# A change to a kernel

A Trainium2 kernel in raw Bass. Each change is traced through the code before it is run; then its result is given, and at the end why.

## The inputs

From the reference program:

~~~python
D_MODEL = 1024
BATCH = 1
SEQ = 256
DEPTH = 2
N_META = 16
CHUNK = 128
PAD = CHUNK
ROPE_THETA = 10000.0
EPS = 1e-6
LB_FLOOR = 1e-30
RET_HEADS = 4
RET_DK = 128
RET_DV = 256
HG_HEADS = 8
HG_DK = 128
HG_DV = 128
DA_HEADS = 8
DA_DH = 64
DA_DV = 2 * DA_DH
N_BRANCH = 3
BRANCH_WIDTH = 1024
D_FF = 2816
CONV_W = 3
Q_BLOCK = 128
MASK_VALUE = -1e30
RET_QK_W = RET_HEADS * RET_DK
RET_V_W = RET_HEADS * RET_DV
HG_K_W = HG_HEADS * HG_DK
HG_V_W = HG_HEADS * HG_DV
DA_QK_W = DA_HEADS * 2 * DA_DH
DA_V_W = DA_HEADS * DA_DV
IN_SPLITS = (RET_QK_W, RET_QK_W, RET_V_W, RET_V_W, HG_K_W, HG_K_W, HG_V_W, HG_V_W, DA_QK_W, DA_QK_W, DA_V_W, N_BRANCH * D_MODEL)
IN_WIDTH = sum(IN_SPLITS)
F32 = jnp.float32
N_EVEN = (DEPTH + 1) // 2
N_ODD = DEPTH // 2
MEM_LEN = 256
NORM_EPS = 1e-6
MLA_HEADS = 8
MLA_NOPE = 64
MLA_ROPE = 32
MLA_QK = MLA_NOPE + MLA_ROPE
MLA_V = 64
MLA_Q_RANK = 384
MLA_KV_RANK = 256
ROPE_BASE = 10000.0
RW_HEADS = 8
RW_HEAD = 64
RW_DIM = RW_HEADS * RW_HEAD
def setup_inputs(seed=0):
    out = dict(first_inputs(seed))
    for name, value in second_inputs(seed + 1).items():
        if name != "x":
            out[name + "_2"] = value
    return out
def setup_inputs(seed=0):
    import zlib
    import numpy as np
    out = dict(_drawn_inputs(seed))
    spreads = {}
    factors = {'da_subln_g': 2.749,
     'ffn_conv_b': 3.36,
     'mla_q_norm_2': 6.647,
     'mla_kv_norm_2': 3.754,
     'mla_q_hnorm_2': 7.172,
     'mla_k_hnorm_2': 7.194,
     'rw_a0_2': 2.961,
     'rw_ln_b_2': 6.118,
     'ssm_conv_b_2': 3.108,
     'xa_norm_x_2': 7.274,
     'xa_norm_mem_2': 5.133,
     'xa_q_hnorm_2': 8.0,
     'xa_k_hnorm_2': 6.944}
    for name, (base, spread) in spreads.items():
        noise = np.random.default_rng([zlib.crc32(name.encode()), seed]).standard_normal(out[name].shape)
        drawn = base * np.exp(spread * noise) if base else spread * noise
        out[name] = __import__('jax').numpy.asarray(drawn.astype(out[name].dtype))
    for name, factor in factors.items():
        out[name] = (out[name] * factor).astype(out[name].dtype)
    return out
~~~

## The kernel

This version passes the check below. Parts that the changes do not touch are left out, as marked.

~~~python
import math
from contextlib import ExitStack
import numpy as np
import concourse.bass as bass
from concourse import mybir
F32 = mybir.dt.float32
F32R = mybir.dt.float32r
I32 = mybir.dt.int32
U8 = mybir.dt.uint8
ALU = mybir.AluOpType
ACT = mybir.ActivationFunctionType
X = mybir.AxisListType.X
P = 128
NT = 272
NM = 16
PW = 25300
NS = 256
# ... lines 18 to 21 left out
def vec_plan():
# ... lines 23 to 30 left out
    at, plan = 0, {}
    for n, w in names:
        plan[n] = (at, w)
# ... lines 34 to 37 left out
MASKS = 17
def const_plan():
    at, plan = 0, {}
    for n, w in CONSTS:
        plan[n] = (at, w)
# ... lines 43 to 46 left out
def w_in_plan():
    at, plan = 0, {}
    for n, w in W_IN:
        plan[n] = at
        at += w
    return plan
class Points:
# ... lines 54 to 69 left out
    def sig(self, name, *points):
        return self.up(name, 1, points)
    def landed(self, name, *points):
        return self.up(name, 16, points)
    def last(self, name):
        return self.sem(name), self.n[name]
    def at(self, *point):
        return self.value[point] if self.counted else (None, 1)
# ... lines 78 to 131 left out
class Proj:
    def __init__(self, name, W, KT, c0, cn, j0, n, x, kind, **aux):
        self.name, self.W, self.KT, self.c0, self.cn, self.j0 = name, W, KT, c0, cn, j0
# ... lines 135 to 137 left out
def bc(ap, n):
    return ap.unsqueeze(len(ap.shape)).broadcast_to(list(ap.shape) + [n])
def build(nc, A, out_ap):
    with ExitStack() as ctx:
        program(nc, A, out_ap, ctx)
def program(nc, A, out_ap, ctx):
# ... lines 144 to 146 left out
    sig, at, last, landed = points.sig, points.at, points.last, points.landed
    NRAW, NHL = 4, 4
    raw = [sb(f"raw{i}", [P, 1024]) for i in range(NRAW)]
    WH = [sb(f"wh{i}", [P, 1024], F32R) for i in range(NHL)]
    WL = [sb(f"wl{i}", [P, 1024], F32R) for i in range(NHL)]
    with nc.sbuf_tensor("xh", [P, 8, NT], F32R) as XH, nc.sbuf_tensor("xl", [P, 8, NT], F32R) as XL:
# ... lines 153 to 155 left out
    plan, nv = vec_plan()
    vec = sb("vec", [P, nv])
    cplan, ncst = const_plan()
    cst = sb("cst", [P, ncst])
    msk = sb("msk", [P, MASKS, P], U8)
    sm = sb("sm", [P, 64])
    TB = sb("tb", [P, 2, NT])
    lam_in = TB[:, :, :].rearrange("p a b -> p (a b)")[:, 0:512]
# ... lines 164 to 168 left out
    with nc.sbuf_tensor("pool", [P, PW], F32) as POOL:
        pass
    with nc.sbuf_tensor("to8704", [P, 8704], F32), nc.sbuf_tensor("dh0", [P, 1, NT], F32R) as DH0:
        pass
    with nc.sbuf_tensor("to14464", [P, 14464], F32), nc.sbuf_tensor("dh1", [P, 3, NT], F32R) as DH1:
        pass
    with nc.sbuf_tensor("to24064", [P, 24064], F32), nc.sbuf_tensor("dh2", [P, 4, NT], F32R) as DH2:
        pass
    with nc.sbuf_tensor("to15360", [P, 15360], F32), nc.sbuf_tensor("dor", [P, 8, NT], F32R) as DOR, \
            nc.sbuf_tensor("rgr", [P, 8, NT], F32R) as RGR:
        pass
    with nc.sbuf_tensor("to14336", [P, 14336], F32), nc.sbuf_tensor("u2h", [P, 8, NS], F32R) as U2H, \
            nc.sbuf_tensor("u2l", [P, 8, NS], F32R) as U2L:
        pass
    with nc.sbuf_tensor("hidh", [P, 22, NT], F32R) as HIDH, nc.sbuf_tensor("hidl", [P, 22, NT], F32R) as HIDL:
        pass
    with nc.sbuf_tensor("to8192", [P, 8192], F32), nc.sbuf_tensor("sgh", [P, 8, NS], F32R) as SGH:
        pass
    with nc.sbuf_tensor("to19584", [P, 19584], F32), nc.sbuf_tensor("sgl", [P, 8, NS], F32R) as SGL, \
            nc.sbuf_tensor("cumr", [P, 384], F32R) as CUMR, nc.sbuf_tensor("idr", [P, P], F32R) as IDR_, \
            nc.sbuf_tensor("ngr", [P, P], F32R) as NGR_, nc.sbuf_tensor("selr", [P, 32], F32R) as SELR:
# ... lines 190 to 192 left out
    def pv(at_, shape, parts=P):
        n = int(np.prod(shape))
        assert at_ + n <= PW, (at_, shape)
        v = POOL[0:parts, at_:at_ + n]
# ... lines 197 to 201 left out
    def C(n, a=0, b=None):
        at_, w = cplan[n]
        return cst[:, at_ + a:at_ + (w if b is None else b)]
    def vc(n, j=0, rows=(0, P)):
        at_, _ = plan[n]
        return vec[rows[0]:rows[1], at_ + j:at_ + j + 1]
# ... lines 208 to 227 left out
    def act(E, o, i, f, scale=1.0, bias=0.0, acc=None):
        use(E, f)
        if acc is None:
            return E.e.activation(o, i, f, bias=bias, scale=scale)
        return E.e.activation(o, i, f, bias=bias, scale=scale, accum_out=acc)
    PIECES = []
    def plan_project(E, p):
        for k0, kn in p.chunks:
            for a in range(0, p.cn, P):
                PIECES.append((p.W[:, k0:k0 + kn, p.c0 + a:p.c0 + a + P], kn, 4 if p.aux.get("dense") else 2))
        return iter(())
    def sp_project(E, p):
        e = E.e
        for _ in range(len(p.chunks) * len(p.js)):
# ... lines 242 to 244 left out
            e.dma_start(piece_views(g)[0], PIECES[g][0]).then_inc(*landed(f"raw{g % NRAW}", ("raw", g)))
        return iter(())
    def piece_views(g):
        n = PIECES[g][1] * P
        return [x[g % m][:, 0:n].rearrange("p (k c) -> p k c", c=P) for x, m in ((raw, NRAW), (WH, NHL), (WL, NHL))]
    def a_split(E, g):
        if g >= len(PIECES):
            return
        src, hi, lo = piece_views(g)
        E.e.wait_ge(*at("raw", g))
        if g >= NHL:
            E.e.wait_ge(*at("mm", g - NHL))
        E.e.activation(hi, src, ACT.Copy).then_inc(*sig("weight_hi", ("hi", g)))
    def g_split(E, g):
        if g >= len(PIECES):
            return
        src, hi, lo = piece_views(g)
        E.e.wait_ge(*at("hi", g))
        _, kn, part = PIECES[g]
        for k in range(0, kn, part):
            ks = range(k, min(k + part, kn))
            s = slice(ks[0], ks[-1] + 1)
# ... lines 267 to 274 stand in the diff
    def operand(E, p, k):
        if p.x == "hid":
            return HIDH[:, k, 0:p.n], HIDL[:, k, 0:p.n]
        if p.x == "u1":
            return DOR[:, k, 0:p.n], RGR[:, k, 0:p.n]
        if p.x == "u2":
            return U2H[:, k, 0:p.n], U2L[:, k, 0:p.n]
# ... lines 282 to 307 left out
    def pe_project(E, p):
# ... lines 309 to 349 left out
    def a_project(E, p):
        rr = E.many(p)
        for k0, kn in p.chunks:
            for mi in range(len(p.js)):
                g, r = E.piece(), rr[mi] if rr else E.banks(1)[0]
                a_split(E, g + NHL - 1)
# ... lines 356 to 363 left out
    def g_project(E, p):
        rr = E.many(p)
        for k0, kn in p.chunks:
            for mi in range(len(p.js)):
                g, r = E.piece(), rr[mi] if rr else E.banks(1)[0]
                g_split(E, g + NHL - 1)
# ... lines 370 to 377 left out
    def linear(E, name, W, KT, c0, cn, x, n, kind, bg=None, rate=0.0, j0=0, **aux):
        Wv = W.rearrange("(k p) c -> p k c", p=P)
        for a in range(0, cn, 256):
            p = Proj(name, Wv, KT, c0 + a, min(256, cn - a), j0 + a // P, n, x, kind, **aux)
            E.run(E.part["project"](E, p), bg, rate)
# ... lines 383 to 387 left out
    def v_scaled(E, p, j, r, g, dst, *names):
        E.e.wait_ge(*at("mm", g))
        E.e.wait_ge(*at("rs", E.nid))
        E.e.tensor_tensor(dst, banks[r % 3][:, 0:p.n], rs[:, 1, 0:p.n], MLT).then_inc(*sig("out_v", ("out", r), *names))
    def a_copy(E, p, j, r, g):
        if p.aux.get("scaled"):
            return
        if (j - p.aux.get("first", 0)) % 2 == 0:
            free_first(E.e, p, j)
            E.e.wait_ge(*at("mm", g))
            E.e.activation(p.aux["dst"][:, j, :], banks[r % 3][:, 0:p.n], ACT.Copy).then_inc(
# ... lines 399 to 408 left out
    def a_tm(E, p, j, r, g):
        E.turn = (a_turned, p, j)
        if j % 2 == 0:
# ... lines 412 to 414 left out
            E.e.activation(TB[:, 0, 0:p.n], banks[r % 3][:, 0:p.n], ACT.Copy).then_inc(
                *sig("out_a", ("out", r), ("staged", p.name, j)))
    def v_tm(E, p, j, r, g):
        E.turn = (v_turned, p, j)
# ... lines 419 to 425 left out
        E.turn = (pe_turn, p, j)
    def g_tm(E, p, j, r, g):
        E.turn = (g_turned,)
# ... lines 429 to 438 left out
    def a_turned(E, p, j):
        r = E.banks(1)[0]
        if j % 2:
# ... lines 442 to 445 left out
            for i, (t0, tn) in enumerate(p.aux["toks"]):
                m = E.e.activation(p.aux["dst"][0:tn, i, j * P:(j + 1) * P], banks[r % 3][0:tn, i * P:(i + 1) * P],
                                   ACT.Copy)
# ... lines 449 to 461 left out
        e, (perm, cc, ss, scale) = E.e, p.aux["rope"]
# ... lines 463 to 469 left out
        E.turn = (v_roped, p, j, r)
# ... lines 471 to 477 left out
        E.turn = (pe_roped, p, j)
# ... lines 479 to 487 left out
    def gain(name, k):
        return lbt[:, 4, k:k + 1] if name == "both" else vc(name, k)
    def U_of(which):
        return {"u1": (DOR, RGR), "u2": (U2H, U2L), "x": (XH, XL)}[which]
    def square_slot(k):
        return BX[:, 0 if k == 0 else 1 + (k - 1) % 3, :]
    def a_made(E, src, k, n, gname, which):
        e = E.e
        e.activation(U_of(which)[0][:, k, 0:n], src[:, k, :], ACT.Copy, scale=gain(gname, k)).then_inc(
            *sig("u_hi", ("uh", E.nid, k)))
        if k >= 4:
            e.wait_ge(*at("acc", E.nid, k - 3))
        e.activation(square_slot(k)[:, 0:n], src[:, k, :], ACT.Square).then_inc(*sig("norm_sq", ("sq", E.nid, k)))
        if gname == "both":
            if k >= 2:
                e.wait_ge(*at("acc2", k - 1))
            e.activation(TB[:, min(k, 1), 0:n], src[:, k, :], ACT.Square, scale=vc("nfin", k)).then_inc(
                *sig("norm_sq", ("sq2", k)))
    def v_made(E, src, k, n, gname, which):
        e, (hi, lo) = E.e, U_of(which)
        e.wait_ge(*at("uh", E.nid, k))
        e.scalar_tensor_tensor(out=lo[:, k, 0:n], in0=src[:, k, :], scalar=gain(gname, k), in1=hi[:, k, 0:n].bitcast(F32),
                               op0=MLT, op1=SUB).then_inc(*sig("u_lo", ("xl", f"u{E.nid}", k)))
    def v_summed(E, k, n, gname):
        e = E.e
        if k > 0:
            e.wait_ge(*at("sq", E.nid, k))
            own(E, "norm_acc")
            e.tensor_tensor(BX[:, 0, 0:n], BX[:, 0, 0:n], square_slot(k)[:, 0:n], ADD).then_inc(
                *sig("norm_acc", ("acc", E.nid, k)))
            if gname == "both":
                e.wait_ge(*at("sq2", k))
                own(E, "norm_acc2")
                e.tensor_tensor(TB[:, 0, 0:n], TB[:, 0, 0:n], TB[:, 1, 0:n], ADD).then_inc(
                    *sig("norm_acc2", ("acc2", k)))
    def a_res(E, p, j, r, g):
        if p.aux["src"] is not None:
            E.e.wait_ge(*at("h", E.nid, j))
            if j == 0 and p.aux["which"] == "u1":
                E.e.wait_ge(*at("mm", E.g - 1))
            a_made(E, p.aux["src"], j, p.aux["nn"], *p.aux["next"], p.aux["which"])
    def v_res(E, p, j, r, g):
        x = p.aux["add"][:, j, 0:p.n]
        E.e.wait_ge(*at("mm", g))
        E.e.tensor_tensor(x, x, banks[place(p, j, r)][:, 0:p.n], ADD).then_inc(*sig("residual", ("out", r), ("h", E.nid, j)))
        if p.aux["src"] is not None:
            n, gname = p.aux["nn"], p.aux["next"][0]
            if j:
                v_made(E, p.aux["src"], j - 1, n, gname, p.aux["which"])
            behind = 1 if gname == "both" else 2
            v_summed(E, j - behind, n, gname)
            if j == 7:
                v_made(E, p.aux["src"], 7, n, gname, p.aux["which"])
                for i in range(8 - behind, 8):
                    v_summed(E, i, n, gname)
    V_EVAC["res"], A_EVAC["res"] = v_res, a_res
# ... lines 544 to 560 stand in the diff
            mm(e, banks[6][:, 0:n], ones, TB[:, 0, 0:n], True, True).then_inc(*sig("norm_sum", ("nsum2",)))
        yield
    def a_root(E, dst, x, n, *points):
        act(E, dst, x, ACT.Ln, scale=1.0 / 1024, bias=EPS6).then_inc(*sig("norm_rs"))
        E.e.wait_ge(*last("norm_rs"))
        act(E, dst, dst, ACT.Exp, scale=-0.5).then_inc(*sig("norm_rs", *points))
    def a_scale(E, src, n, gname):
        e = E.e
        e.wait_ge(*at("nsum", E.nid))
        if E.nid == 0:
            e.wait_ge(*at("eps"))
        if gname == "both":
# ... lines 573 to 575 left out
        else:
            a_root(E, rs[:, 1, 0:n], banks[7][:, 0:n], n, ("rs", E.nid))
        yield
        if gname in UNSCALED:
            return
        yield
        for k in range(0, 8, 2):
            for i in (k, k + 1):
                e.wait_ge(*at("nx", E.ep, i))
                e.activation(XH[:, i, 0:n], BX[:, i % 4, 0:n], ACT.Copy).then_inc(*sig("x_hi", ("xh", E.ep, i)))
            yield
    def v_scale(E, src, n, gname):
        e = E.e
        if gname == "both":
# ... lines 590 to 595 left out
            e.tensor_tensor(rs[:, 1, 0:n], rs[:, 1, 0:n], rs[:, 0, 0:n], MLT).then_inc(*sig("second", ("rs", E.nid)))
# ... lines 597 to 605 left out
        if gname in UNSCALED:
            return
        e.wait_ge(*at("rs", E.nid))
        for k in range(0, 12, 2):
# ... lines 610 to 614 left out
            if k < 8:
                if k >= 4:
                    e.wait_ge(*last("x_lo_v"))
                for i in (k, k + 1):
                    e.scalar_tensor_tensor(out=BX[:, i % 4, 0:n], in0=src[:, i, :], scalar=vc(gname, i), in1=rs[:, 1, 0:n],
                                           op0=MLT, op1=MLT).then_inc(*sig("norm_x", ("nx", E.ep, i)))
            yield
    def a_halves(E, src, n, after):
# ... lines 623 to 626 left out
        for k in range(0, 2 * hk, hk):
            e.activation(XH[:, k:k + hk, 0:n], src[:, k:k + hk, :], ACT.Copy).then_inc(*sig("x_hi", ("xh", E.ep, k)))
    def v_halves(E, src, n, after):
        e, hk = E.e, src.shape[1] // 2
        for k in range(0, 2 * hk, hk):
            e.wait_ge(*at("xh", E.ep, k))
            e.tensor_tensor(XL[:, k:k + hk, 0:n], src[:, k:k + hk, :], XH[:, k:k + hk, 0:n].bitcast(F32), SUB).then_inc(
# ... lines 634 to 644 stand in the diff
        e.wait_ge(*last("eps"))
        e.memset(EPS6, 1e-6)
        e.memset(EPSL, 64e-5)
# ... lines 648 to 655 stand in the diff
        e.wait_ge(*last(name))
        act(E, tmp, tmp, ACT.Exp, scale=-1.0).then_inc(*sig(name))
        e.wait_ge(*last(name))
        act(E, tmp, tmp, ACT.Ln, bias=ONE).then_inc(*sig(name, key))
    def a_sigm(E, x, scale, name, key):
        e = E.e
        act(E, x, x, ACT.Exp, scale=-scale).then_inc(*sig(name))
        e.wait_ge(*last(name))
        act(E, x, x, ACT.Ln, bias=ONE[0:x.shape[0]]).then_inc(*sig(name))
        e.wait_ge(*last(name))
        act(E, x, x, ACT.Exp, scale=-1.0).then_inc(*sig(name, key))
    LA = float(np.log(np.float32(1e-30)))
    def v_scalars(E):
        e = E.e
        e.wait_ge(*at("in2"))
        e.tensor_copy(msk[:, :, :], POOL[:, 12288:12288 + MASKS * P].rearrange("p (a b) -> p a b", b=P)).then_inc(
# ... lines 672 to 678 stand in the diff
        e.wait_ge(*at("sc", "l1"))
        e.scalar_tensor_tensor(out=lbt[:, 1, :], in0=lbt[:, 0, :], scalar=0.0, in1=lbt[:, 5, :], op0=MIN,
                               op1=SUB).then_inc(*sig("sc_v", ("sc", "m1")))
        yield
        e.wait_ge(*last("sc_v"))
        e.tensor_scalar(lbt[:, 1, :], lbt[:, 1, :], LA, None, MAX).then_inc(*sig("sc_v"))
        e.wait_ge(*at("sc", "l2"))
# ... lines 686 to 691 left out
        for li in range(2):
# ... lines 693 to 695 left out
            for j, dstc in ((0, a), (1, b)):
                q = o + 128 * j
                e.tensor_tensor(lam_in[:, q:q + 64], lam_in[:, q:q + 64], lam_in[:, q + 64:q + 128], MLT).then_inc(
                    *sig("sc_v"))
                e.wait_ge(*last("sc_v"))
                e.tensor_reduce(dstc, lam_in[:, q:q + 64], X, ADD).then_inc(*sig("sc_v", ("lamdot", li, j)))
# ... lines 702 to 706 left out
            e.tensor_scalar(sm[:, 8 * li + 3:8 * li + 4], vc(f"sg{li}"), 1.0 - init, None, MLT).then_inc(
                *sig("sc_v", ("lam", li)))
# ... lines 709 to 744 left out
    def v_hgrn_prep(E, li):
# ... lines 746 to 770 left out
        def sums(hp):
# ... lines 772 to 775 left out
            for i in range(2):
                m = e.tensor_tensor_scan(f[:, i, :], ONE.broadcast_to([P, NT]), T1[:, i, :], 0.0, MLT, ADD)
# ... lines 778 to 909 left out
    def a_hgrn(E, li):
# ... lines 911 to 915 left out
        def far(n, half, lv):
            if lv == 7:
# ... lines 918 to 920 left out
                e.activation(AT12, banks[6][:, :].rearrange("p (h q) -> p h q", q=P), ACT.Copy).then_inc(
# ... lines 922 to 929 left out
        for u in range(HG_STEPS):
# ... lines 931 to 946 left out
            if hh is not None:
# ... lines 948 to 950 left out
                e.activation(BX[:, 2 + hh % 2, 0:NT], hg_banks(hh)[0][:, 0:NT], ACT.Square).then_inc(
                    *sig("hg_sq", ("hg_sq", li, hh)))
            yield
    def pe_hgrn(E, li):
# ... lines 955 to 1043 left out
        def __init__(self, name, heads, maps, q, k, v, qtiles, ktiles, causal, probs, turned, row, bk, st0, lam=None,
                     ready=(), vready=()):
# ... lines 1046 to 1116 left out
    def v_att(E, a, values):
        e = E.e
        for u in range(len(a.units) + 1):
            if u < len(a.units):
# ... lines 1121 to 1135 left out
                if a.maps == 2:
                    e.tensor_scalar(st[0:nq, 6:7], st[0:nq, 5:6], a.lam[0:nq], None, MLT).then_inc(*sig("at_v"))
# ... lines 1138 to 1169 left out
    def a_att(E, a, values):
        e = E.e
        for u in range(len(a.units) + 1):
            if u < len(a.units):
# ... lines 1174 to 1177 left out
                for m_, b in enumerate(a.score_banks(u)):
# ... lines 1179 to 1181 left out
                    act(E, pb[0:nq, m_, 0:nk], banks[b][0:nq, 0:nk], ACT.Exp, bias=st[0:nq, m_:m_ + 1],
                        acc=st[0:nq, 2 + m_:3 + m_]).then_inc(*sig("at_exp", ("at_exp", a.name, u, m_)))
                yield
            if u:
# ... lines 1186 to 1197 left out
                if qi == len(a.qtiles) - 1:
                    if values == "norm":
# ... lines 1200 to 1202 left out
                        e.activation(BX[:, 2, 0:NT], banks[a.bk[3 + hh % 2]][:, 0:NT], ACT.Square).then_inc(
# ... lines 1204 to 1213 left out
                    else:
# ... lines 1215 to 1217 left out
                        e.activation(a.dst(hh), banks[a.bk[3 + hh % 2]][r0:r0 + a.v(0, 0).shape[1], 0:a.nq_all],
                                     ACT.Copy).then_inc(*sig("at_out_a", ("at_out", a.name, hh)))
    def diff(li):
        a = Att(f"da{li}", 8, 2, lambda hh, m_: DQ[64 * m_:64 * m_ + 64, hh, :], lambda hh, m_: DK[64 * m_:64 * m_ + 64, hh, :],
# ... lines 1222 to 1224 left out
                lam=sm[:, 8 * li + 2:8 * li + 3], ready=[(f"dq{li}", 7), (f"dk{li}", 7), ("hg_bh", li, 7)],
                vready=[(f"dv{li}", 6), (f"dv{li}", 7)])
        a.gain = sm[:, 8 * li + 3:8 * li + 4]
        return a
    def pe_diff(E, li):
# ... lines 1230 to 1237 left out
    def v_diff(E, li):
        E.e.wait_ge(*at("lam", li))
# ... lines 1240 to 1247 left out
    def pe_ret(E, li):
# ... lines 1249 to 1303 left out
    def a_ret(E, li):
        e = E.e
        for u in range(RT_STEPS):
            hh = rt_head(u, 3)
            if hh is not None:
                if hh == 0:
                    e.wait_ge(*at("gated", li))
                for e2 in range(2):
                    e.wait_ge(*at("rt_o", li, hh, e2))
                    e.activation(RO[:, 2 * hh + e2, :], banks[(7, 3)[e2]][:, 0:NT], ACT.Copy).then_inc(
# ... lines 1314 to 1316 left out
                for e2 in range(2):
                    e.wait_ge(*at("rt_copy", li, hh, e2))
                    e.activation(BX[:, 2 + e2, 0:NT], RO[:, 2 * hh + e2, :], ACT.Square).then_inc(
# ... lines 1320 to 1329 left out
    def a_gates(E, li):
# ... lines 1331 to 1334 left out
        act(E, RO, HGR, ACT.Sigmoid).then_inc(*sig("gates", ("hg_gate", li)))
        yield
        for j in (16, 8, 0):
            for jj in (j + 6, j + 7):
                e.wait_ge(*at(f"mg{li}", jj))
            act(E, MG[:, j:j + 8, :], MG[:, j:j + 8, :], ACT.Sigmoid).then_inc(*sig("gates", ("gates", li, j // 8)))
# ... lines 1341 to 1353 left out
    def other_gates(E, li):
        for _ in range(4):
            yield
    def v_branch(E, p, j, r, g):
# ... lines 1358 to 1360 left out
        if j == 0:
            e.wait_ge(*at("gates", p.aux["li"], n_))
# ... lines 1363 to 1372 left out
    def a_split_do(E, li):
        e = E.e
        e.wait_ge(*at("at_out", f"da{li}", 7))
        for a, b, hi in DH:
            e.activation(hi[:, :, :], DO[:, a:b, :], ACT.Copy).then_inc(*sig("br_hi", ("do_hi", li, a)))
# ... lines 1378 to 1387 left out
    def other_split(E, li):
        for _ in range(5):
            yield
    def a_split_bh(E, li):
# ... lines 1392 to 1394 left out
        for a in (0, 4):
            e.activation(XH[:, a:a + 4, :], BH[:, a:a + 4, :], ACT.Copy).then_inc(*sig("br_hi", ("bh_hi", li, a)))
# ... lines 1397 to 1402 left out
    def a_split_rg(E, li):
        e = E.e
        e.wait_ge(*at("mm", E.do_done))
        for a in (0, 4):
            e.wait_ge(*at("rgated", li, a // 4))
            e.activation(DOR[:, a:a + 4, :], RG[:, a:a + 4, :], ACT.Copy).then_inc(*sig("br_hi", ("rg_hi", li, a)))
# ... lines 1409 to 1422 left out
    def a_sum_hi(E, p, j):
# ... lines 1424 to 1427 left out
        e.activation(XH[:, j, :], YB[:, j, :], ACT.Copy).then_inc(*sig("br_hi", ("yb_hi", li, j)))
# ... lines 1429 to 1487 left out
        E.rest = [("sig", j)]
    def a_glu_rest(E, name):
        e = E.e
        for what, j in E.rest:
# ... lines 1492 to 1497 left out
            else:
                e.wait_ge(*at("hid", name, j))
                slot = FT[:, CV_[q], :] if E.conv else FT[:, 2 + j % 4, 0:NS]
                e.activation(HIDH[:, j, 0:slot.shape[1]], slot, ACT.Copy).then_inc(*sig("hid_hi", ("hh", name, j)))
        E.rest = []
# ... lines 1503 to 1510 left out
        E.lo = []
# ... lines 1512 to 1521 left out
        E.rest = []
# ... lines 1523 to 1525 left out
        E.rest = [("sig", j)]
# ... lines 1527 to 1532 left out
        E.rest = [("part", j)]
# ... lines 1534 to 1541 left out
        E.rest = [("part", j)]
# ... lines 1543 to 1550 left out
    def v_gate(E, p, j, r, g):
# ... lines 1552 to 1554 left out
        if j == 0:
            e.wait_ge(*at("rs", E.nid))
            e.tensor_tensor(rs[:, 0, 0:NS], rs[:, 1, 0:NS], rs[:, 1, 0:NS], MLT).then_inc(*sig("out_v", ("rs2", E.nid)))
        e.tensor_tensor(x, o, rs[:, 1, 0:NS], MLT).then_inc(*sig("out_v", ("scaled", p.name, j)))
        e.wait_ge(*at("rs2", E.nid))
# ... lines 1560 to 1568 left out
        E.rest = [("part", j)]
# ... lines 1570 to 1578 left out
        E.rest = [("part", j)]
    A_EVAC["gate"], V_EVAC["gate"], A_EVAC["val"], V_EVAC["val"] = a_gate, v_gate, a_val, v_val
    def glu(E, name, W, n, conv, halfway=None):
        Wv = W.rearrange("(k p) c -> p k c", p=P)
        E.rest, E.lo, E.conv = [], [], conv is not None
# ... lines 1584 to 1603 left out
    def a_second(E):
        e = E.e
        e.dma_start(MEM, A["mem"].rearrange("p (k t) -> p k t", t=NS)).then_inc(*landed("mem"))
        e.dma_start(POSI, A["pos"].broadcast_to([96, NS])).then_inc(*landed("mem", ("mem",)))
        for dst_, src_ in ((UKV, A["mla_w_ukv"].rearrange("(k p) c -> p k c", p=P)),
                           (LW[0:64, 0:512], A["rw_w2"]), (LW[64:128, 0:512], A["rw_a2"]), (LW[:, 512:1024], A["rw_g2"])):
            e.dma_start(dst_, src_).then_inc(*landed("small"))
        e.wait_ge(*at("gains"))
    def a_queries(E):
        e = E.e
        e.wait_ge(*at("lo_done", "f1", HID // P - 1))
        e.dma_start(UQ, A["mla_w_uq"].rearrange("(k p) c -> p k c", p=P)).then_inc(*landed("small", ("small",)))
    def v_second(E):
        c0 = plan["scw"][0]
# ... lines 1618 to 1620 left out
        c0 = plan["sgn"][0]
        E.e.tensor_scalar(vec[:, c0:c0 + 16], vec[:, c0:c0 + 16], 0.5, None, MLT).then_inc(*sig("second", ("halved",)))
        p0, p1 = plan["nfin"][0], plan["evn"][0]
        E.e.tensor_tensor(lbt[:, 4, :], vec[:, p0:p0 + 8], vec[:, p1:p1 + 8], MLT).then_inc(*sig("second", ("gains",)))
# ... lines 1625 to 1658 left out
    def a_side(E):
# ... lines 1660 to 1666 left out
        act(E, C3[:, :], C3[:, :], ACT.Square).then_inc(*sig("side_a", ("sines",)))
# ... lines 1668 to 1670 left out
        for k in range(8):
            act(E, SQM[:, k, :], MEM[:, k, :], ACT.Square).then_inc(*sig("side_a", ("mem_sq", k)))
# ... lines 1673 to 1704 left out
    def a_mem_x(E, i):
# ... lines 1706 to 1708 left out
        for k in range(8):
            e.activation(XH[:, k, 0:NS], MEM[:, k, :], ACT.Copy, scale=vc(f"xm{i}", k)).then_inc(
                *sig("x_hi", ("xh", E.ep, k)))
    def a_sq1(E, x, name, key, after):
# ... lines 1713 to 1715 left out
        E.e.activation(BX[0:x.shape[0], 2, 0:n], x, ACT.Square).then_inc(*sig(name, key))
    def a_rs1(E, bank, rows, n, feat, name, key, slot=0):
# ... lines 1718 to 1720 left out
        act(E, x, x, ACT.Exp, scale=-0.5).then_inc(*sig(name, key))
# ... lines 1722 to 1798 left out
    def a_x_square(E, i, hh):
# ... lines 1800 to 1803 left out
        e.activation(BX[:, 2 + hh % 2, 0:NS], Q_[:, hh, :], ACT.Square).then_inc(*sig("cross_a", ("qn_sq", i, hh)))
# ... lines 1805 to 1817 left out
        act(E, x, x, ACT.Exp, scale=-0.5).then_inc(*sig("cross_a", ("qn_rs", i, hh)))
    def v_x_norm(E, i, hh):
        E.e.wait_ge(*at("qn_rs", i, hh))
        E.e.scalar_tensor_tensor(out=Q_[:, hh, :], in0=Q_[:, hh, :], scalar=vc(f"xq{i}"), in1=TB[:, hh % 2, 0:NS], op0=MLT,
                                 op1=MLT).then_inc(*sig("cross_v", ("qn", i, hh)))
# ... lines 1823 to 1862 left out
    def a_x_turned(E, i, hh):
# ... lines 1864 to 1866 left out
        E.e.activation(XTW[hh % 2], two(5), ACT.Copy).then_inc(*sig("cross_a", ("x_turned", i, hh)))
# ... lines 1868 to 1878 left out
    def a_x_hi(E, i, hh):
        E.e.wait_ge(*at("x_o", i, hh))
        E.e.activation(XH[:, hh, 0:NS], banks[6][:, 0:NS], ACT.Copy).then_inc(*sig("x_hi", ("xh", f"xo{i}", hh)))
# ... lines 1882 to 1919 left out
    def a_latent(E):
        e = E.e
        for i, (a0, kn, gn, feat) in enumerate(LATENT):
# ... lines 1923 to 1926 left out
            for k in range(kn):
                e.wait_ge(*at("lat", a0 + k))
                e.activation(BX[:, k, 0:NS], CL[:, a0 + k, :], ACT.Square).then_inc(*sig("cn_sq", ("cn_sq", i, k)))
# ... lines 1930 to 1990 left out
    def a_heads(E):
        for hh in range(8):
            E.e.wait_ge(*at("uk", hh))
            E.e.activation(KH[0:64, hh, :], banks[5 + hh % 2][0:64, 0:NS], ACT.Copy).then_inc(*sig("heads_a", ("kh", hh)))
            yield
        for ti in range(2):
            E.e.wait_ge(*at("uv", ti))
            E.e.activation(VH[:, ti, :], banks[3 + ti][:, :], ACT.Copy).then_inc(*sig("heads_a", ("vh", ti)))
            yield
    def a_mla_prep(E, buf):
        e = E.e
        for hh in range(8):
# ... lines 2003 to 2008 left out
            e.activation(BX[0:96, 2 + buf, 0:NS], x, ACT.Square).then_inc(*sig("mp_sq", ("mp_sq", buf, hh)))
# ... lines 2010 to 2170 left out
    def a_rw_prep(E):
# ... lines 2172 to 2184 left out
        for q in range(2):
            yield
            e.wait_ge(*at("lora", 2, q))
            e.activation(GG[:, 2 * q:2 * q + 2, :], pairs(7), ACT.Copy).then_inc(*sig("rw_a", ("gg", q)))
            yield
        e.wait_ge(*at("kk"))
        act(E, KSQ, KK, ACT.Square).then_inc(*sig("rw_a", ("kk_sq",)))
# ... lines 2192 to 2197 left out
        act(E, TMP, TMP, ACT.Ln, scale=float(2 ** 20)).then_inc(*sig("rw_a"))
        e.wait_ge(*last("rw_a"))
        act(E, TMP, TMP, ACT.Exp, scale=-0.5, bias=E20).then_inc(*sig("rw_a", ("kk_rs",)))
# ... lines 2201 to 2205 left out
        before = None
# ... lines 2207 to 2275 left out
    def a_yy(E, c, lv):
        for q in range(2):
# ... lines 2278 to 2280 left out
            E.e.activation(YY[:, 4 * q:4 * q + 4, :], fours(3 + q), ACT.Copy).then_inc(*sig("rw_a", ("yy", c, lv, q)))
# ... lines 2282 to 2339 left out
    def a_solve(E, c):
# ... lines 2341 to 2343 left out
        E.e.activation(UU, banks[c][:, :], ACT.Copy).then_inc(*sig("rw_a", ("uu", c)))
# ... lines 2345 to 2380 left out
    def a_out(E, c):
        E.e.wait_ge(*at("yo_s", c))
        E.e.activation(YO[:, :, c * P:(c + 1) * P], fours(0), ACT.Copy).then_inc(*sig("rw_a", ("yo", c)))
# ... lines 2384 to 2392 left out
        for i, src in enumerate((BT, KT_)):
# ... lines 2394 to 2521 left out
    def a_rw_main(E):
# ... lines 2523 to 2525 left out
        for c in range(2):
            e.wait_ge(*at("vt_t", c))
            e.activation(VT[:, c, :], banks[c][:, :], ACT.Copy).then_inc(*sig("rw_a", ("vt", c)))
        for i in range(2):
            e.wait_ge(*at("tk_t", i))
            e.activation(TK_[:, i, :], banks[(2, 7)[i]][:, :], ACT.Copy).then_inc(*sig("rw_a", ("tk", i)))
# ... lines 2532 to 2546 left out
        act(E, BX[:, :, 0:NS], YO, ACT.Square).then_inc(*sig("rw_a", ("var_sq",)))
# ... lines 2548 to 2551 left out
        act(E, T2_, T2_, ACT.Exp, scale=-0.5).then_inc(*sig("rw_a", ("var",)))
# ... lines 2553 to 2583 left out
        act(E, DT, DT, ACT.Exp, scale=-1.0).then_inc(*sig("dt_s"))
    def a_dt_log(E):
        E.e.wait_ge(*last("dt_s"))
        act(E, DT, DT, ACT.Ln, bias=ONE[0:32]).then_inc(*sig("dt_s", ("dt_l",)))
        act(E, sm[0:32, 52:53], vc("sal", 0, (0, 32)), ACT.Exp).then_inc(*sig("dt_s", ("dt_a",)))
    def v_dt_sum(E):
# ... lines 2590 to 2597 left out
        e.tensor_tensor_scan(CUM, ONE[0:32].broadcast_to([32, NS]), CUM, 0.0, MLT, ADD).then_inc(*sig("dt_v", ("dt",)))
# ... lines 2599 to 2612 left out
    def a_dt_halves(E):
# ... lines 2614 to 2616 left out
        e.activation(CUR[0:32, NS:384], CUM[:, P:NS], ACT.Copy).then_inc(*sig("cum_hi", ("cum_hi",)))
# ... lines 2618 to 2623 left out
    def a_ssd_consts(E):
# ... lines 2625 to 2628 left out
        e.activation(SEL[32:64], ident[32:64, 32:64], ACT.Copy).then_inc(*sig("ssd_consts", ("ssd_consts",)))
# ... lines 2630 to 2636 left out
        E.e.scalar_tensor_tensor(out=Z[:, 0:4, :], in0=XC[:, 12:16, :], scalar=1.0, in1=Z[:, 0:4, :], op0=ADD,
                                 op1=MLT).then_inc(*sig("z_gate", ("z_first",)))
# ... lines 2639 to 2713 left out
        E.late = []
# ... lines 2715 to 2770 left out
    def a_ssd_kept(E, g):
        E.e.wait_ge(*at("cb_s", g, 1))
        E.e.activation(CB[:, g, NS:384], banks[6][:, 0:P], ACT.Copy).then_inc(*sig("cb_a", ("cb", g, 1)))
# ... lines 2774 to 2780 left out
        E.last_turn = j
# ... lines 2782 to 2788 left out
    def a_ssd_turned(E, j):
        if j % 2:
            E.e.wait_ge(*at("xtk_s", j))
            E.e.activation(XTK[:, :, j * P:(j + 1) * P], banks[7][:, 0:NS].rearrange("p (a b) -> p a b", a=2),
                           ACT.Copy).then_inc(*sig("xtk_a", ("xtk", j)))
    def pe_ssd_row(E, hh):
# ... lines 2795 to 2801 left out
        mm(e, B[:, 0:384], SEL[:, hh:hh + 1].broadcast_to([64, P]), CUR, True, False)
# ... lines 2803 to 2836 left out
        E.e.scalar_tensor_tensor(out=XC[:, j, :], in0=XC[:, j, :], scalar=vc("sd", j), in1=banks[5 + j % 2][:, 0:NS],
                                 op0=MLT, op1=ADD).then_inc(*sig("ssd_y", ("ssd_y", j)))
# ... lines 2839 to 2842 left out
    def a_ssd_square(E, j):
        E.e.wait_ge(*at("gz", j))
        E.e.activation(Z[:, j, :], XC[:, j, :], ACT.Square).then_inc(*sig("gq", ("gq", j)))
# ... lines 2846 to 2882 left out
        E.totals = [g]
# ... lines 2884 to 2902 left out
    def a_gn_hi(E, k):
        E.e.wait_ge(*at("gn", k))
        if k == 8:
            E.e.wait_ge(*at("mm", E.z_end))
        E.e.activation(sg_halves(k)[0], XC[:, k:k + 2, :], ACT.Copy).then_inc(*sig("x_hi", ("xh", "sg", k)))
    def v_gn_lo(E, k):
        hi, lo = sg_halves(k)
        E.e.wait_ge(*at("xh", "sg", k))
# ... lines 2911 to 2919 stand in the diff
        E.settle()
        E.ep += 1
        E.side = E.bg("scale", src, n, gname)
    def res(E, name, W, KT, x, n, add, src, nn, following, which, **aux):
        E.nid += 1
        E.do("table")
        linear(E, name, W, KT, 0, 1024, x, n, "res", add=add, src=src, nn=nn, next=(following,), which=which, **aux)
# ... lines 2927 to 2929 left out
    def cross(E, i):
        norm(E, hs_, NS, f"xn{i}")
        E.got, E.heads, E.live = 0, 0, []
        bg = E.bg("cross", i, [[3, 9]])
        linear(E, f"xq{i}", A["xa_wq"][i], 8, 0, 512, "u2", NS, "cq", bg, 1.25, dst=Q_, made=f"u{E.nid}")
# ... lines 2935 to 2937 left out
        res(E, f"xo{i}", A["xa_wo"][i], 4, "x", NS, hs_, hs_, NS, f"fn{i}", "u2", made=f"xo{i}", early=3)
    def memory_kv(E, i, K_, V_, bg, rate):
        E.ep += 1
        E.do("mem_x", i)
        linear(E, f"mk{i}", A["xa_wkv"][i], 8, 0, 512, "x", NS, "copy", bg, rate, dst=K_)
        linear(E, f"mv{i}", A["xa_wkv"][i], 8, 512, 512, "x", NS, "tm", bg, rate, dst=V_, toks=TK2, tiles=4)
    def ffn(E, i):
        norm(E, hs_, NS, f"fn{i}")
        glu(E, f"g{i}", A["ffn_w13"][i], NS, None)
        res(E, f"fo{i}", A["ffn_w2"][i], 22, "hid", NS, hs_, None if i else hs_, NS, "odn", "u2", dense=True)
    def walk(E):
        E.do("begin")
        E.do("prime")
        E.do("all_made", h, NT, "nm0", "u1")
        norm(E, h, NT, "nm0")
        for li in range(2):
            def w_in(name, kind, bg=None, rate=0.0, **aux):
                linear(E, f"{name}{li}", A["w_in"][li], 8, AT_IN[name], dict(W_IN)[name], "x", NT, kind, bg, rate, **aux)
            bg = E.bg("scalars") if li == 0 else None
            linear(E, f"hf{li}", A["w_in"][li], 8, AT_IN["hf"], 1024, "u1", NT, "copy", bg, 0.25, dst=HK, scaled=True,
                   made=f"u{E.nid}")
# ... lines 2959 to 2964 left out
            bg = E.bg("hgrn", li)
# ... lines 2966 to 2971 left out
            bg = E.bg("diff", li)
# ... lines 2973 to 2978 left out
            bg = chain(E.bg("split_do", li), E.bg("gates", li), E.bg("ret", li), E.bg("rgate", li), E.bg("split_rg", li))
            w_in("rg", "copy", bg, 0.4, dst=RG)
            E.do("split_bh", li)
            linear(E, f"br{li}2", A["w_branch"][li, 2], 8, 0, 1024, "do", NT, "branch", bg, 0.4, branch=2, base=True, li=li,
                   made=f"do{li}")
            E.do_done = E.g - 1
            linear(E, f"br{li}1", A["w_branch"][li, 1], 8, 0, 1024, "x", NT, "branch", bg, 0.4, branch=1, base=False, li=li,
# ... lines 2986 to 2988 left out
            linear(E, f"br{li}0", A["w_branch"][li, 0], 8, 0, 1024, "rg", NT, "branch", branch=0, base=False, li=li,
                   made=f"rg{li}")
            E.settle()
            res(E, f"wo{li}", A["w_out"][li], 8, "x", NT, h, h, NT, f"nf{li}", "u1", made=f"yb{li}")
            norm(E, h, NT, f"nf{li}")
            glu(E, f"f{li}", A["w_ffn_in"][li], NT, (f"cw{li}", f"cb{li}"), "second" if li else None)
            if li == 0:
                res(E, f"fl{li}", A["w_ffn_out"][li], 22, "hid", NT, h, h, NT, "nm1", "u1", dense=True)
                norm(E, h, NT, "nm1")
        res(E, "fl1", A["w_ffn_out"][1], 22, "hid", NT, h, hs_, NS, "both", "x", dense=True)
        E.do("queries")
        norm(E, hs_, NS, "both")
        WI = A["ev_w_in"]
        E.got = 0
        bg = chain(E.bg("side"), E.bg("shift"))
        made = f"u{E.nid}"
# ... lines 3005 to 3020 left out
        res(E, "evo", A["ev_w_out"], 8, "x", NS, hs_, hs_, NS, "xn0", "u2")
        cross(E, 0)
        ffn(E, 0)
        norm(E, hs_, NS, "odn")
        WO = A["od_w_in"]
        linear(E, "z", WO, 8, 0, 512, "u2", NS, "copy", dst=Z, scaled=True, made=f"u{E.nid}")
        linear(E, "dt", WO, 8, 5024, 128, "u2", NS, "dt", made=f"u{E.nid}")
        bg = E.bg("ssd_steps")
        linear(E, "bc", WO, 8, 4096, 512, "u2", NS, "xbc", bg, 0.5, j0=16, scaled=True, made=f"u{E.nid}")
# ... lines 3030 to 3036 left out
        E.z_end = E.g - 1
        drain(bg)
        bg = E.bg("ssd_norm", 2, 3)
        E.nid += 1
        E.do("table")
        E.run(E.part["project"](E, Proj("odo", A["od_w_out"].rearrange("(k p) c -> p k c", p=P), 16, 0, 1024, 0, NS, "sg",
                                        "res", made="sg", wide=True, add=hs_, src=hs_, nn=NS, next=("xn1",), which="u2")),
              bg, 1.0)
        drain(bg)
        cross(E, 1)
        ffn(E, 1)
# ... lines 3048 to 3054 stand in the diff
          "late": pe_late, "ssd": ssd, "ssd_norm": ssd_norm, "ssd_scores": pe_ssd_scores, "ssd_turn": pe_ssd_turn,
          "ssd_row": pe_ssd_row, "ssd_values": pe_ssd_values, "gn_total": pe_gn_total}
    V = {"project": v_project, "begin": v_begin, "scale": v_scale, "all_made": v_all_made, "halves": v_halves, "scalars": v_scalars,
         "hgrn_prep": v_hgrn_prep, "hgrn": v_hgrn, "diff": v_diff, "ret": v_ret, "gates": v_gates, "rgate": v_rgate, "split_do": v_split_do, "split_bh": v_split_bh, "split_rg": v_split_rg,
         "glu_end": v_glu_end, "gains": v_second, "side": v_side, "mem_x": v_mem_x, "latent": v_latent, "heads": v_heads,
         "mla": v_mla, "key_norm": v_key_norm, "rw_prep": v_rw_prep, "rw_gaps": v_rw_gaps, "rw_main": v_rw_main, "shift": v_shift, "cross": cross_heads, "x_norm": v_x_norm,
         "x_max": v_x_max, "x_prob": v_x_prob, "x_lo": v_x_lo, "ssd_steps": ssd_steps, "dt_sum": v_dt_sum,
# ... lines 3062 to 3064 left out
    AC = {"project": a_project, "begin": a_begin, "prime": a_prime, "scale": a_scale, "all_made": a_all_made, "table": a_table, "second": a_second, "queries": a_queries, "halves": a_halves,
          "scalars": a_scalars, "hgrn_prep": a_hgrn_prep, "hgrn": a_hgrn, "diff": a_diff, "ret": a_ret, "gates": a_gates,
          "rgate": a_rgate, "split_do": a_split_do, "split_bh": a_split_bh, "split_rg": a_split_rg, "glu_end": a_glu_end, "side": a_side, "mem_x": a_mem_x, "latent": a_latent,
# ... lines 3068 to 3073 left out
    GP = {"project": g_project, "prime": g_prime, "hgrn_prep": g_hgrn_prep, "rw_main": g_rw_main, "move_kv": g_move_kv,
          "back_kv": g_back_kv}
    walk(Lane("plan", Counting(), PLAN))
    for part in (SP, PE, V, AC, GP):
        walk(Lane("count", Counting(), part))
    points.counted, points.n = True, {}
    with nc.Block() as block:
# ... lines 3081 to 3084 left out
        def _(e):
            walk(Lane("pe", e, PE))
# ... lines 3087 to 3095 left out
def constants():
    plan, total = const_plan()
    c = np.zeros((P, total), np.float32)
    def put(name, a):
        a = np.asarray(a, np.float32)
        at, w = plan[name]
# ... lines 3102 to 3134 left out
    m = np.zeros((P, MASKS, P), np.float32)
# ... lines 3136 to 3144 left out
    return c, m.reshape(P, MASKS * P)
def kernel(**inputs):
# ... lines 3147 to 3149 left out
    I = {k: np.asarray(v) for k, v in inputs.items()}
    vplan, nv = vec_plan()
    vec = np.zeros((P, nv), np.float32)
    def put(name, a):
        a = np.asarray(a)
        at, w = vplan[name]
        a = a.reshape(-1, P) if a.size % P == 0 else a.reshape(1, -1)
        vec[0:a.shape[1], at:at + a.shape[0]] = a.T
# ... lines 3158 to 3170 left out
    for name, src in (("evn", "ev_norm_2"), ("qn", "mla_q_norm_2"), ("kvn", "mla_kv_norm_2"), ("qh", "mla_q_hnorm_2"),
                      ("kh", "mla_k_hnorm_2"), ("mu", "rw_mu_2"), ("w0", "rw_w0_2"), ("a0", "rw_a0_2"),
                      ("kk", "rw_k_k_2"), ("ka", "rw_k_a_2"), ("rk", "rw_r_k_2"), ("lng", "rw_ln_g_2"),
                      ("lnb", "rw_ln_b_2"), ("odn", "od_norm_2"), ("scb", "ssm_conv_b_2"), ("sdt", "ssm_dt_bias_2"),
                      ("sal", "ssm_a_log_2"), ("sgn", "ssm_gnorm_2")):
# ... lines 3176 to 3178 left out
    cst, masks = constants()
    def fold(a):
        return a.T.reshape(8, P, -1).transpose(1, 0, 2).reshape(P, -1)
    arrays = {
        "h0": fold(np.concatenate([I["meta"], I["x"][0]], 0)), "mem": fold(I["mem_2"][0]), "pos": I["positions_2"].reshape(1, NS), "vecs": vec,
        "consts": cst, "masks": masks, "lam": np.ascontiguousarray(I["da_lambda"].reshape(1, 512)),
# ... lines 3185 to 3192 left out
    sent, A = {}, {}
    for name, a in arrays.items():
        a = np.ascontiguousarray(a)
        sent[f"in_{name}"] = a
        A[name] = nc.dram_tensor(f"in_{name}", a.shape, _mybir.dt.from_np(a.dtype), kind="ExternalInput").ap()
# ... lines 3198 to 3202 left out
~~~

## The check

Each version is built for the chip and then run in the instruction-level simulator with its race detector on. The run must end, and the outputs must be finite and agree with the reference within bounds. A version can fail by a data race, a semaphore race, a deadlock, NaN or inf, wrong values, a read of memory that it has not written, or a refusal by the build. The simulator fills memory that was never written with NaN and refuses most reads of bytes that still belong to an earlier tile.

## Change 1, to the kernel above

~~~diff
--- before.py
+++ after.py
@@ -267,8 +267,8 @@
             E.e.tensor_tensor(lo[:, s, :], src[:, s, :], hi[:, s, :].bitcast(F32), SUB).then_inc(
                 *sig("weight_lo", *[("lo", g, i) for i in ks]))
     def a_prime(E):
-        for g in range(NHL - 1):
-            a_split(E, g)
+        a_table(E)
+        a_split(E, 0)
     def g_prime(E):
         for g in range(NHL - 1):
             g_split(E, g)
@@ -544,17 +544,34 @@
     def a_table(E):
         use(E, ACT.Ln)
     def a_all_made(E, src, n, gname, which):
-        E.e.wait_ge(*at("in"))
+        e = E.e
         for k in range(8):
-            a_made(E, src, k, n, gname, which)
+            if k % 4 == 0:
+                e.wait_ge(*at("in", k // 4))
+            e.activation(U_of(which)[0][:, k, 0:n], src[:, k, :], ACT.Copy, scale=gain(gname, k)).then_inc(
+                *sig("u_hi", ("uh", E.nid, k)))
+        e.dma_start(cst[:, :], A["consts"]).then_inc(*landed("in_c", ("in_c",)))
+        a_split(E, 1)
+        c0 = plan["nm0"][0]
+        assert c0 == 0
+        e.dma_start(vec[:, 8:], A["vecs"][:, 8:]).then_inc(*landed("in2"))
+        e.dma_start(lam_in, A["lam"].broadcast_to([P, 512])).then_inc(*landed("in2"))
+        e.dma_start(POOL[:, 12288:12288 + MASKS * P], A["masks"]).then_inc(*landed("in2", ("in2",)))
+        a_split(E, 2)
+        for k in range(8):
+            if k >= 4:
+                e.wait_ge(*at("acc", E.nid, k - 3))
+            e.activation(square_slot(k)[:, 0:n], src[:, k, :], ACT.Square).then_inc(*sig("norm_sq", ("sq", E.nid, k)))
     def v_all_made(E, src, n, gname, which):
         for k in range(8):
             v_made(E, src, k, n, gname, which)
-            v_summed(E, k - 1, n, gname)
-        v_summed(E, 7, n, gname)
+        for k in range(8):
+            v_summed(E, k, n, gname)
     def pe_scale(E, src, n, gname):
         e = E.e
         e.wait_ge(*at("acc", E.nid, 7))
+        if E.nid == 0:
+            e.wait_ge(*at("in_c"))
         mm(e, banks[7][:, 0:n], ones, BX[:, 0, 0:n], True, True).then_inc(*sig("norm_sum", ("nsum", E.nid)))
         if gname == "both":
             e.wait_ge(*at("acc2", 7))
@@ -634,11 +651,11 @@
                 *sig("x_lo_v", *[("xl", E.ep, kk) for kk in range(k, k + hk)]))
     def a_begin(E):
         e = E.e
-        e.dma_start(h[:, :, :], A["h0"].rearrange("p (k t) -> p k t", t=NT)).then_inc(*landed("in"))
-        e.dma_start(vec[:, :], A["vecs"]).then_inc(*landed("in"))
-        e.dma_start(cst[:, :], A["consts"]).then_inc(*landed("in", ("in",)))
-        e.dma_start(POOL[:, 12288:12288 + MASKS * P], A["masks"]).then_inc(*landed("in2"))
-        e.dma_start(lam_in, A["lam"].broadcast_to([P, 512])).then_inc(*landed("in2", ("in2",)))
+        c0 = plan["nm0"][0]
+        e.dma_start(vec[:, c0:c0 + 8], A["vecs"][:, c0:c0 + 8]).then_inc(*landed("in"))
+        h0 = A["h0"].rearrange("p (k t) -> p k t", t=NT)
+        e.dma_start(h[:, 0:4, :], h0[:, 0:4, :]).then_inc(*landed("in", ("in", 0)))
+        e.dma_start(h[:, 4:8, :], h0[:, 4:8, :]).then_inc(*landed("in", ("in", 1)))
     def v_begin(E):
         e = E.e
         e.memset(sm[:, :], 0.0).then_inc(*sig("eps"))
@@ -648,8 +665,6 @@
         e.memset(E20, 10.0 * math.log(2.0))
         e.memset(LOW, LA)
         e.memset(ONE, 1.0).then_inc(*sig("eps", ("eps",)))
-    def pe_begin(E):
-        E.e.wait_ge(*at("in"))
     def a_logsig(E, tmp, src, name, key):
         e = E.e
         act(E, tmp, src, ACT.Abs).then_inc(*sig(name))
@@ -672,7 +687,7 @@
             *sig("sc_v", ("msk",)))
         yield
         p0, p1 = plan["hlb0"][0], plan["hlb1"][0]
-        e.wait_ge(*at("in"))
+        e.wait_ge(*at("in_c"))
         e.tensor_tensor(lbt[:, 0, :], vec[:, p1:p1 + 8], vec[:, p0:p0 + 8], SUB).then_inc(*sig("sc_v", ("sc", "d")))
         e.wait_ge(*last("sc_v"))
         e.tensor_scalar(lbt[:, 4, :], lbt[:, 0, :], -1.0, None, MLT).then_inc(*sig("sc_v", ("sc", "nd")))
@@ -2911,9 +2926,11 @@
         E.e.tensor_tensor(lo, XC[:, k:k + 2, :], hi.bitcast(F32), SUB).then_inc(
             *sig("x_lo_v", ("xl", "sg", k), ("xl", "sg", k + 1)))
     def sp_store(E):
-        E.e.wait_ge(*at("h", E.nid, 7))
-        E.e.dma_start(out_ap.rearrange("p (k t) -> p k t", t=NS), hs_).then_inc(*landed("stored", ("stored",)))
-        E.e.wait_ge(*at("stored"))
+        o = out_ap.rearrange("p (k t) -> p k t", t=NS)
+        for a, b in ((0, 4), (4, 6), (6, 7), (7, 8)):
+            E.e.wait_ge(*at("h", E.nid, b - 1))
+            E.e.dma_start(o[:, a:b, :], hs_[:, a:b, :]).then_inc(*landed("stored", ("stored", b)))
+        E.e.wait_ge(*at("stored", 8))
     AT_IN = w_in_plan()
     hs_ = h[:, :, NM:NT]
     def norm(E, src, n, gname):
@@ -3048,7 +3065,7 @@
         E.do("store")
     PLAN = {"project": plan_project}
     SP = {"project": sp_project, "store": sp_store}
-    PE = {"project": pe_project, "begin": pe_begin, "scale": pe_scale, "hgrn": pe_hgrn, "diff": pe_diff, "ret": pe_ret, "gates": other_gates, "split_do": other_split,
+    PE = {"project": pe_project, "scale": pe_scale, "hgrn": pe_hgrn, "diff": pe_diff, "ret": pe_ret, "gates": other_gates, "split_do": other_split,
           "side": pe_side, "latent": pe_latent, "heads": pe_heads,
           "mla": pe_mla, "key_norm": pe_key_norm, "rw_prep": pe_rw_prep, "rw_main": pe_rw_main, "shift": pe_shift, "cross": cross_heads, "x_total": pe_x_total,
           "x_scores": pe_x_scores, "x_turn": pe_x_turn, "x_values": pe_x_values, "x_early": pe_x_early, "ssd_steps": ssd_steps, "dt_turn": pe_dt_turn,
~~~

### Trace

1. The hunks, in order.
   - `a_prime`: three `a_split` calls become `a_table(E)` plus `a_split(E, 0)`. It touches raw/WH slots, the semaphores raw0..2 and weight_hi, and the ScalarE table.
   - `a_all_made`: `at("in")` becomes `at("in", k // 4)`. All eight high parts come first, then the DMA of `cst` (semaphore in_c), split 1, three DMAs on in2 (`vec[:, 8:]`, `lam_in` in TB, masks at POOL 12288), split 2, and eight squares into BX.
   - `v_all_made`: all `v_made`, then all `v_summed`.
   - `pe_scale`: a wait on in_c when `E.nid == 0`.
   - `a_begin`: three DMAs on "in": `vec[:, 0:8]`, `h[:, 0:4]`, `h[:, 4:8]`.
   - `pe_begin` and its entry in PE are removed.
   - `v_scalars` waits for in_c in place of "in".
   - `sp_store`: four stores on "stored", one final wait.

2. Weight splits. `a_split(E, 0)` waits for raw piece 0, and pieces 1 and 2 are split inside `a_all_made`. `g_prime` still does `g_split` for 0, 1 and 2, each behind `at("hi", g)`. `a_project` begins with `a_split(E, g + NHL - 1)`, which is piece 3 at g = 0. Pieces 0, 1, 2, 3 are therefore each split once and in order, and `g >= NHL` is false for all four. `walk` runs "begin", "prime", "all_made", so ACT issues its three DMAs on "in" before it waits for raw 0. The raw loads come from SP and need nothing of ACT for the first four slots. This closes.

3. The ordering of squares and sums, asked as a deadlock question. ACT issues the highs uh 0..7. VectorE runs `v_made` 0..7, each waiting for `uh`, then the sums. `v_summed(0)` does nothing. ACT squares k = 0..3 without a wait. At k = 4 it waits for acc 1, which needs sq 1, already issued. At k = 7 it waits for acc 4, which needs sq 4. Slots: k = 1 uses slot 1, k = 4 uses 1 + 3 % 3 = 1 behind acc 1, and k = 7 uses 1 + 6 % 3 = 1 behind acc 4. `BX[:, 0]` is written by square 0, and acc 1 waits for sq 1, a higher count on the same ScalarE semaphore. No cycle and no overwrite. The DMA issues before split 1 need nothing from VectorE. The splits at 1 and 2 need raw 1 and raw 2 only.

4. `a_begin`, with values. `landed` is `self.up(name, 16, points)`, and `last` returns `self.sem(name), self.n[name]`, so a name has one semaphore with a running count. The lines give:
   - `vec[:, c0:c0 + 8]` ... `landed("in")`: total 16.
   - `h[:, 0:4, :]` ... `landed("in", ("in", 0))`: total 32.
   - `h[:, 4:8, :]` ... `landed("in", ("in", 1))`: total 48.

   All three are issued by ACT with no wait between them. At k = 0 ACT executes `e.wait_ge(*at("in", k // 4))`, that is in >= 32, and at k = 4, in >= 48.

5. Question: can in >= 32 be met while the first two DMAs are incomplete? The third DMA is already in flight and posts to the same semaphore. Each operand has 128 partitions as its slowest dimension, so each DMA uses 16 engines, and each posts +1 when its share lands. The Trainium skill, "DMA: Bandwidth & Descriptors", says that completion is not FIFO per issuing engine and that two DMAs in flight on one semaphore let a later one's early increments fill the count. It asks for one semaphore per in-flight slot.

   A concrete case: vec gives 16, the first half of h gives 15, and one engine that has finished its share of both gives +1 for the second half. The sum is 32. The remaining engine's 8 partitions of `h[:, 0:4]` have not landed. The per-engine strong ordering does not help, since the missing increment belongs to another engine.

   The next instruction reads `src[:, 0, :]` with `gain("nm0", 0)`, so it may read bytes that are still missing.

6. Does the older form have this? It waited only for `("in",)` at 48, the sum of its three DMAs, and nothing else was on that semaphore. A total can be met in only one way. The intermediate value 32 is new. The wait for 48 at k = 4 is again a total and is sound.

7. in_c and in2. in_c has one DMA and a wait at 16. in2 has three DMAs, and the point `("in2",)` is the third, at 48, a total. `v_scalars` waits for in2 before the msk copy and later reads `vec` at hlb0 and hlb1, which lie in `vec[:, 8:]`. in2 covers them although the nearer wait is in_c. `assert c0 == 0` ties columns 0..7 to nm0. The highs read only those columns, so the DMA into column 8 onwards overlaps nothing there. This closes as far as the printed readers go; readers of `vec` and `cst` in left-out lines are not judged.

8. PE. `pe_scale` for nid 0 waits for acc 7 and in_c before `ones` is read. The projection of u1 uses DOR, RGR and the weights, which have their own waits. SP has no "begin" entry either, so a missing PE entry matches existing use.

9. `sp_store`. The waits are for `("h", nid, 3)`, 5, 6, 7 on the residual semaphore, raised by VectorE after each `v_res` j. Each slice 0:4, 4:6, 6:7, 7:8 is covered by its last column's increment. The only wait on "stored" is for the fourth DMA, at 64, a total. The four regions of the output are disjoint. This closes.

10. `a_table` in `a_prime` sets the Ln table before the Copy activations. The Trainium skill ("ScalarE: Activation LUTs") says that copy is in every set, so the splits are unaffected.

11. Weighing. Deadlock, slot reuse and the store close. What remains is the wait for 32 in step 5: it can be met by different sets of increments of three unordered DMAs. It is the first data wait on "in" and lies on every run's path, whatever the timing. A checker of semaphores can object to the wait itself, before any value differs. A stale read of `h` would be the consequence. The forecast is a semaphore race on "in"; the remaining doubt is whether the simulator treats DMAs of one queue as finishing in order.

Verdict before the run: it fails with a semaphore race (chance of passing: 24 in 100).

### Result

The version failed with a semaphore race.

~~~text
SemaphoreRace: Activation (I-30127) waits for semaphore $194 s_in >= 32, which can be met by Activation (I-30120) (incremented it to 16), Activation (I-30121) (incremented it to 32) and also by Activation (I-30121) (incremented it to 32), Activation (I-30122) (incremented it to 48): on hardware the wait may pass after either.
~~~

## Trying a fix

Step 5 found this: I-30127 is the wait for ("in", 0), s_in >= 32; I-30120 and I-30121 are the DMAs it needs, and I-30122, counted to 48, is the `h[:, 4:8, :]` load that can fill it. That load needs its own semaphore.

~~~diff
--- before.py
+++ after.py
@@ -656,5 +656,5 @@
         h0 = A["h0"].rearrange("p (k t) -> p k t", t=NT)
         e.dma_start(h[:, 0:4, :], h0[:, 0:4, :]).then_inc(*landed("in", ("in", 0)))
-        e.dma_start(h[:, 4:8, :], h0[:, 4:8, :]).then_inc(*landed("in", ("in", 1)))
+        e.dma_start(h[:, 4:8, :], h0[:, 4:8, :]).then_inc(*landed("in_h", ("in", 1)))
     def v_begin(E):
         e = E.e
~~~

The wait for 32 on "in" becomes the total of the gain columns and the first half of `h`; the wait at k = 4 becomes 16 on "in_h", the total of one DMA. The early start of columns 0 to 3 stays. One more semaphore is taken, and its room is not printed. The larger doubt is a left-out reader of `vec` or `cst` that relied on the old single wait, a fault the first message could hide. Chance of passing: 82 in 100.

The patched version passed the check.

In the patched code both waits on the input loads are totals, 32 on "in" and 16 on "in_h", and the check accepts them. The patch cures the fault and gives up nothing of the change; it costs one semaphore, and the patched version was not run on a chip. The doubt about a left-out reader of `vec` or `cst` did not show in the run. No printed line needs the same mend: "in2" and "stored" are waited for only at their totals.

## Why change 1 failed

When several DMAs that nothing orders against each other share a semaphore and are in flight at a wait, the wait is safe only at the total of all of them. An increment that the wait does not count does no harm if it is ordered after the wait, or after the increments that the wait counts; the `h[:, 4:8, :]` load was ordered after neither. This follows from the Trainium skill's DMA page, which step 5 uses. The same page reports stale partitions on trn2, so a chip could be harmed too. Before the change the printed waits on "in" were for 48, the total of its three DMAs.

The trace in hindsight. The forecast was right. Steps 4 and 5 decided it, and they hold. Step 5's example (16 + 15 + 1) leaves part of `h` missing, while the message's alternative leaves out the `vec` DMA; both follow from the same wait. The open doubt in step 11, whether DMAs of one queue count as finishing in order, is settled for this wait: the checker does not count their increments on one semaphore as ordered. The pass of the patched version agrees with the closed steps on deadlock, slots, in2 and the store, in the simulator only. Step 8 rested partly on left-out lines of `pe_project`, and step 10 on the left-out `use`.

To carry over. When a change splits one input wait into stages, check for each stage that every DMA on that semaphore which the value does not count is ordered after the wait or after the DMAs that it counts. Where it is ordered after neither, an intermediate value such as 32 of 48 can be met by the wrong DMAs.
